# A change to a kernel

A Trainium2 kernel in Tile for eight cores. Each change is traced through the code before it is run; then its result is given, and at the end why.

## The inputs

From the reference program:

~~~python
D_MODEL = 1024
BATCH = 1
SEQ = 512
DEPTH = 2
N_HEADS = 8
Q_LORA = 256
KV_LORA = 128
QK_NOPE = 64
QK_ROPE = 32
QK_DIM = QK_NOPE + QK_ROPE
V_DIM = 64
ATTN_WIDTH = N_HEADS * V_DIM
ROPE_THETA = 10000.0
Q_BLOCK = 128
D_SSM = 512
GROUP_CH = 16
N_GROUPS = D_SSM // GROUP_CH
STATE = 64
DT_MIN = 0.001
DT_MAX = 0.1
D_FF = ((8 * D_MODEL + 3 * 256 - 1) // (3 * 256)) * 256
IN_COLS = Q_LORA + KV_LORA + QK_ROPE + D_SSM + 2 * D_MODEL
EPS = 1e-6
kernel_name = "mla_s5_gated_hybrid_encoder"
~~~

The reference program's inputs, by name, type and shape, before any split over the cores:

~~~text
x: bfloat16 [1, 512, 1024]
norm1_g: bfloat16 [2, 1024]
w_in: bfloat16 [2, 1024, 2976]
q_lat_g: bfloat16 [2, 256]
w_uq: bfloat16 [2, 256, 768]
kv_lat_g: bfloat16 [2, 128]
w_uk: bfloat16 [2, 128, 512]
w_uv: bfloat16 [2, 128, 512]
q_norm_g: bfloat16 [2, 96]
k_norm_g: bfloat16 [2, 96]
w_attn_up: bfloat16 [2, 512, 1024]
ssm_lam_re: bfloat16 [2, 2, 32, 64]
ssm_lam_im: bfloat16 [2, 2, 32, 64]
ssm_log_dt: bfloat16 [2, 2, 32]
ssm_b_re: bfloat16 [2, 2, 32, 64, 16]
ssm_b_im: bfloat16 [2, 2, 32, 64, 16]
ssm_c_re: bfloat16 [2, 2, 32, 16, 64]
ssm_c_im: bfloat16 [2, 2, 32, 16, 64]
ssm_d: bfloat16 [2, 512]
w_glu: bfloat16 [2, 512, 2048]
w_o: bfloat16 [2, 1024, 1024]
norm2_g: bfloat16 [2, 1024]
w_ffn_gate: bfloat16 [2, 1024, 2816]
w_ffn_up: bfloat16 [2, 1024, 2816]
w_ffn_down: bfloat16 [2, 2816, 1024]
~~~

## The kernel

This version passes the check below. Parts that the changes do not touch are left out, as marked.

~~~python
import math
from contextlib import ExitStack
import ml_dtypes
import numpy as np
import concourse.bass as bass
from concourse import mybir
ALU = mybir.AluOpType
AF = mybir.ActivationFunctionType
AX = mybir.AxisListType
BF = mybir.dt.bfloat16
F32 = mybir.dt.float32
FH = mybir.dt.float16
# ... lines 13 to 15 left out
NL = 2
SEQ = 512
FF = 352
FT = (128, 128, 96)
# ... lines 20 to 36 left out
def _consts():
# ... lines 38 to 54 left out
    ch = 8.0 * np.arange(64)
    kv = np.concatenate([np.arange(9), ch, np.arange(9)[::-1], ch]).astype(np.float32)
# ... lines 57 to 60 left out
    cf = np.concatenate([pair, np.tile(kv, (128, 1)), sg, 2 * math.pi * (1 - 1e-6) * sg[:, 1:2]], 1).astype(np.float32)
# ... lines 62 to 66 left out
    return ident, cb, cf, rope
def kernel(tc, ins, outs):
    nc = tc.nc
    V, S, T, D = nc.vector, nc.scalar, nc.tensor, nc.sync
# ... lines 71 to 82 left out
    P = InOrder()
# ... lines 84 to 89 left out
    with ExitStack() as es:
# ... lines 91 to 93 left out
        wk = es.enter_context(tc.sbuf_pool(name="wk", bufs=1))
        ps = es.enter_context(tc.psum_pool(name="ps", bufs=3))
        def mm(nm):
            return ps.tile([128, 512], F32, name=nm, tag="mm", bufs=3)
        def sm(nm, shape=(128, 512), dt=F32):
            return ps.tile(list(shape), dt, name=nm, tag="sm", bufs=3)
        def bb(nm, shape=(128, 512), dt=F32):
            return ps.tile(list(shape), dt, name=nm, tag="bb", bufs=2)
# ... lines 102 to 116 left out
        for ch in range(2):
            D.dma_start(out=xb[ch * 64:ch * 64 + 64, :], in_=ins["x"][0][:, ch * 512:ch * 512 + 512])
        cf = cp.tile([128, cf_np.shape[1]], F32, name="cf")
        S.dma_start(out=cf[:], in_=cf_d[:])
# ... lines 121 to 124 left out
        P.dma_start(out=ldt[:], in_=ins["ssm_log_dt"][:, :, :].rearrange("l d g -> (l d g)").partition_broadcast(128))
# ... lines 126 to 135 left out
        pair = cf[:, 0:128]
        kv = [cf[:, 128:201], cf[:, 201:274]]
        sgn = cf[:, 274:275]
        sgn2 = cf[:, 275:276]
        s2pi = cf[:, 276:277]
        glat = cp.tile([128, NL, 256], BF, name="glat")
        qkg = cp.tile([128, NL, 2, 96], BF, name="qkg")
        ropet = cp.tile([128, 64], F32, name="ropet")
        gx = wk.tile([128, 512], BF, name="gx", tag="a1")
        g2 = wk.tile([2, 2, NL, 512], BF, name="g2", tag="ya")
        gT = cp.tile([128, 2, NL, 8], F32, name="gT")
        wlat, wug, wuq, wuk, wuv, wau, wgl, wo, wfu, wfd = ({} for _ in range(10))
        def wsl(l):
            return ins["w_in"][l].rearrange("(k p) c -> p k c", p=128)
        def load_lat(l, h):
            if h == 0:
                wlat[l] = wp.tile([128, 8, 416], BF, name=f"wlat{l}", tag="wlat")
            return [D.dma_start(out=wlat[l][:, h * 4:h * 4 + 4, :], in_=wsl(l)[:, h * 4:h * 4 + 4, 0:416])]
# ... lines 154 to 160 left out
        def load_u(l):
            t = wug[l] = wp.tile([128, 8, 320], BF, name=f"wug{l}", tag="wug")
            return [D.dma_start(out=t[:, :, 0:64], in_=wsl(l)[:, :, bass.ds(pid * 64 + 416, 64)])]
# ... lines 164 to 167 left out
        def load_br(l):
# ... lines 169 to 172 left out
            t = wau[l] = wp.tile([128, 4, 128], BF, name=f"wau{l}", tag="wau")
            return r + [D.dma_start(out=t[:], in_=ins["w_attn_up"][l].rearrange("(p j) c -> p j c", j=4))]
        def load_o(l):
            t = wo[l] = wp.tile([128, 8, 1024], BF, name=f"wo{l}", tag="wo")
            wsrc = ins["w_o"][l].rearrange("(k p) c -> p k c", p=128)
            return [D.dma_start(out=t[:, h * 2:h * 2 + 2], in_=wsrc[:, h * 2:h * 2 + 2]) for h in range(4)]
        def load_f(l):
            t = wfu[l] = wp.tile([128, 8, 2, FF], BF, name=f"wfu{l}", tag="wfu")
            r = []
            for h in range(2):
                for z, nm in enumerate(("w_ffn_gate", "w_ffn_up")):
                    wsrc = ins[nm][l].rearrange("(k p) c -> p k c", p=128)
                    for ch in range(2):
                        k0 = ch * 4 + h * 2
# ... lines 187 to 191 left out
        def load_gx():
            for ch in range(2):
                D.dma_start(out=gx[ch * 64:ch * 64 + 64, :], in_=ins["norm1_g"][0:1, ch * 512:ch * 512 + 512].partition_broadcast(64))
        def load_g2():
            for n, nm in enumerate(("norm1_g", "norm2_g")):
                D.dma_start(out=g2[:, n], in_=ins[nm][:, :].rearrange("l (c f) -> c l f", c=2))
        def behind(dmas, mm_):
            for d in dmas:
                tc.add_manual_dep(d.ins, mm_.ins.name,
                                  mybir.DependencyInfo(mybir.DependencyClass.Sync, mybir.DependencyReason.DATA))
        load_gx()
        load_lat(0, 0)
        pid = D.partition_id()
        load_lat(0, 1)
# ... lines 206 to 211 stand in the diff
            D.dma_start(out=cin[:, :, z, :], in_=ins[nm][:, :, :, :, :].rearrange("l d g c p -> (g c) (l d) p"))
        D.dma_start(out=ropet[:], in_=rope_d[bass.ds(pid * 128, 128), :])
# ... lines 214 to 220 stand in the diff
        cg = cp.tile([128, NL, 2, 32], F32, name="cg")
        sgt = cp.tile([128, NL, 2, 32], F32, name="sgt")
        def rope_tables(l, E):
            for z in range(2):
                E.tensor_tensor(cg[:, l, z, :], ropet[:, 0:32], qkg[:, l, z, 64:96], op=ALU.mult)
                E.tensor_tensor(sgt[:, l, z, 0:16], ropet[:, 32:48], qkg[:, l, z, 80:96], op=ALU.mult)
                E.tensor_tensor(sgt[:, l, z, 16:32], ropet[:, 48:64], qkg[:, l, z, 64:80], op=ALU.mult)
        st = {}
        bpad = cp.tile([128, 8, 240], FH, name="bpad")
        V.memset(bpad[:], 0.0)
        lam = cp.tile([128, 2, 16], F32, name="lam")
        dt = cp.tile([128, 16], F32, name="dt")
        are = cp.tile([128, 16], F32, name="are")
# ... lines 234 to 238 left out
        def tab_lam():
            plam = bb("plam", (128, 2, 16), BF)
# ... lines 241 to 253 left out
        def tab_small(l):
# ... lines 255 to 260 left out
            V.tensor_scalar(r9[:], t9[:], MAGIC, MAGIC, op0=ALU.add, op1=ALU.subtract)
            V.tensor_tensor(t9[:], t9[:], r9[:], op=ALU.subtract)
            sin9 = st["sin9"] = cp.tile([128, 8, 9], F32, name=f"sin9{l}", tag="sin9")
            S.activation(r9[:], t9[:], AF.Sin, scale=math.pi)
            S.activation(sin9[:], t9[:], AF.Sin, scale=2 * math.pi * (1 - 1e-6))
# ... lines 266 to 281 left out
        def tab_rnd(l, E):
            turn, rnd = st["turn"], st["rnd"]
            E.tensor_scalar(rnd[:], turn[:], MAGIC, MAGIC, op0=ALU.add, op1=ALU.subtract)
            E.tensor_tensor(turn[:], turn[:], rnd[:], op=ALU.subtract)
        def tab_sin(l):
            turn, rnd = st["turn"], st["rnd"]
            sinR = st["sinR"] = cp.tile([128, 8, 64], FH, name=f"sinR{l}", tag="sinR")
            S.activation(rnd[:], turn[:], AF.Sin, scale=math.pi)
            S.activation(sinR[:], turn[:], AF.Sin, scale=s2pi)
            S.activation(rnd[:], rnd[:], AF.Square)
        def tab_cos(l):
            mag = st["mag"]
            cos9 = st["cos9"] = cp.tile([128, 8, 9], F32, name=f"cos9{l}", tag="cos9")
            V.tensor_scalar(cos9[:], st["r9"][:], -2.0, 1.0, op0=ALU.mult, op1=ALU.add)
# ... lines 296 to 299 left out
        def tab_rot(l):
            cosR = st["cosR"] = cp.tile([128, 8, 64], FH, name=f"cosR{l}", tag="cosR")
            if l == 0:
                S.activation(cosR[:], st["rnd"][:], AF.Copy, scale=-2.0, bias=1.0)
            else:
                P.tensor_scalar(cosR[:], st["rnd"][:], -2.0, 1.0, op0=ALU.mult, op1=ALU.add)
        def tab_den(l):
# ... lines 307 to 311 left out
            V.tensor_tensor(den[:], den[:], dn2[:], op=ALU.add)
            V.reciprocal(den[:], den[:])
        def tab_b(l, E, mid=None):
# ... lines 315 to 330 left out
            E.tensor_tensor(cre[:], cre[:], tq[:], op=ALU.add)
# ... lines 332 to 337 left out
        def tab_bb(l):
# ... lines 339 to 349 left out
            V.tensor_tensor(bb1[:], bb1[:], tb[:], op=ALU.add)
# ... lines 351 to 353 left out
        def tab_in(z):
            if z == 0:
                st["pb"] = bb("pb", (128, 2, 16, 16), BF)
# ... lines 357 to 366 left out
        def tab_c0():
            pc = st["pc"] = bb("pc", (128, 2, 4, 64), BF)
# ... lines 369 to 371 left out
        def tab_c1(nms):
            pc = st["pc"]
            for nm, z, sc in (("c1", 0, sgn2), ("c2", 1, -1.0), ("c1s", 0, -1.0), ("c2s", 1, sgn)):
                if nm in nms:
                    t = st[nm] = cp.tile([128, 16, 16], BF, name=nm)
                    S.activation(t[:].rearrange(fl), pc[:, z].rearrange(fl), AF.Copy, scale=sc)
        def tab_d():
            pcd = bb("pcd", (128, 8), BF)
            T.transpose(pcd[:], din[:].rearrange(fl), ident[0:8, 0:8])
            st["pcd"] = pcd
        S1, TG, GA, GB = {}, {}, {}, {}
        dgc = cp.tile([128, 8, 128], BF, name="dgc")
        def tab_dg(l):
            for g in range(4):
                if l == 0:
                    S.activation(dgc[:, g, :], ident, AF.Copy, scale=dcol[:, g:g + 1])
                else:
                    P.tensor_scalar_mul(dgc[:, l * 4 + g, :], ident, dcol[:, l * 4 + g:l * 4 + g + 1])
        def tab_wb(l, z, E, ds=range(2)):
# ... lines 391 to 396 left out
            for d in ds:
                ks = slice(7, None, -1) if d == 0 else slice(8, 0, -1)
                E.tensor_tensor(t[:, d * 4:d * 4 + 4], pw_[:, d * 4:d * 4 + 4, ks].unsqueeze(3).to_broadcast(s4),
                                bb_[:, :, d * 4:d * 4 + 4].rearrange("p c a -> p a c").unsqueeze(2).to_broadcast(s4), op=ALU.mult)
        def tab_wsum(l, E):
            E.tensor_tensor(st["wb"][:], st["wt0"][:], st["wt1"][:], op=ALU.add)
        def tab_s1(l):
            wb = st["wb"]
            s1 = S1[l] = cp.tile([128, 8, 128], FH, name=f"s1_{l}", tag="s1_")
            pS = bb(f"pS{l}", (128, 8, 128), FH)
            for dg in range(8):
                T.transpose(pS[:, dg, :], wb[:, dg].rearrange(fl), identh[:])
            st["pS"] = pS
        def tab_s1c(l):
            S.copy(S1[l][:], st["pS"][:])
        GSP = {"a": ("c1", "c2", ALU.add, GA), "b": ("c2s", "c1s")}
        def tab_gm(l, nm, z, E):
            t = st[f"g{nm}{z}"] = cp.tile(sh9, FH, name=f"gt{z}{nm}_{l}", tag=f"gt{z}{nm}")
            c = st[GSP[nm][z]]
            GB[(l, nm, z)] = t
            r = []
            for ds in (slice(0, 4), slice(4, 8)) if E is P else (slice(0, 8),):
                sh = [128, ds.stop - ds.start, 9, 16]
                r.append(E.tensor_tensor(t[:, ds], (st["pr"], st["pi"])[z][:, ds].unsqueeze(3).to_broadcast(sh),
                                         c[:, l * 8 + ds.start:l * 8 + ds.stop].unsqueeze(2).to_broadcast(sh), op=ALU.mult))
            return r
        def tab_ga(l, nm, E):
            _, _, op, dst = GSP[nm]
            t = dst[l] = cp.tile(sh9, FH, name=f"g{nm}{l}", tag=f"g{nm}")
            E.tensor_tensor(t[:], st[f"g{nm}0"][:], st[f"g{nm}1"][:], op=op)
# ... lines 427 to 433 stand in the diff
                for ti in range(8):
                    bpf = bpad[:, g, (7 - ti) * 16:(7 - ti) * 16 + 128]
                    bpb = bpad[:, 4 + g, (7 - ti) * 16:(7 - ti) * 16 + 128]
                    T.matmul(pT[:, o + ti * 16:o + 128], lhsT=bpf, rhs=ga[:, g, 0:8 - ti, :].rearrange(fl), start=(ti == 0), stop=False)
                    if ti == 0:
                        T.matmul(pT[:, o:o + 128], lhsT=ident, rhs=dgc[:, l * 4 + g, :], start=False, stop=False)
                    T.matmul(pT[:, o:o + (ti + 1) * 16], lhsT=bpb, rhs=ga[:, 4 + g, 8 - ti:9, :].rearrange(fl), start=False, stop=(ti == 7))
        def tab_tg(l):
            tg = TG[l] = cp.tile([128, 4, 128], FH, name=f"tg{l}", tag="tg")
            S.copy(tg[:].rearrange(fl), st["pT"][:])
        def split(src, nm, tag, shape, eng=None):
            hi = wk.tile(shape, FH, name=f"{nm}hi", tag=f"{tag}hi")
# ... lines 446 to 453 left out
        def warm(n):
# ... lines 455 to 457 left out
            dm = mm(f"warm{nwarm[0]}")
            for _ in range(n):
                T.matmul(dm[:], lhsT=xb[:, 0:128], rhs=xb[:], start=True, stop=True)
        def spare(pt_, n):
            for _ in range(n):
                T.matmul(pt_[:, 256:512], lhsT=xb[:, 0:128], rhs=xb[:, 0:256], start=True, stop=True)
        def fill(w):
            w() if callable(w) else warm(w)
        def norm(xr, n, l, nm, prec, w=(0, 0)):
# ... lines 467 to 470 left out
            pss = sm(f"pss{nm}")
            T.matmul(pss[:, 0:1], lhsT=pair, rhs=ss[:], start=True, stop=True)
            ms = wk.tile([128, 1], F32, name=f"ms{nm}", tag="ms")
            V.tensor_scalar(ms[:], pss[:, 0:1], 1.0 / 1024, EPS, op0=ALU.mult, op1=ALU.add)
# ... lines 475 to 479 left out
            if prec:
                V.tensor_copy(identh[:], ident)
                x32 = wk.tile([128, 512], F32, name=f"x32{nm}", tag="zs")
# ... lines 483 to 485 left out
            def tr(z, src, h):
                hs = slice(h * 256, h * 256 + 256)
                ov = owns[z][:].rearrange("p k r -> p (k r)")
                pt = sm(f"pt{nm}{z}{h}", (128, 256), FH)
                for b in range(2):
                    T.transpose(pt[:, b * 128:b * 128 + 128], src[:, h * 256 + b * 128:h * 256 + b * 128 + 128], identh[:])
                V.tensor_copy(ov[:, hs], pt[:])
                return ov[:, hs]
# ... lines 494 to 514 left out
        class Deferred:
            def __init__(self, n, l, nm, rs, s_prev, base):
# ... lines 517 to 524 left out
                self.hs = wk.tile([128, 1], F32, name=f"hs{nm}", tag="dhs", bufs=2)
                P.tensor_scalar_mul(self.hs[:], self.s[:], 0.5)
                self.bs = base
            def base(self):
                self.x = wk.tile([128, 512], F32, name=f"xs{self.nm}", tag="xsc")
                S.activation(self.x[:], self.bs[:], AF.Copy, scale=self.s[:])
            def add(self, p0, p1, cs, src):
                V.scalar_tensor_tensor(self.x[p0:p1, cs], src, self.hs[p0:p1], self.x[p0:p1, cs], op0=ALU.mult, op1=ALU.add)
# ... lines 533 to 536 left out
            def half(self, h):
                ks = slice(h * 4, h * 4 + 4)
                pt = ps.tile([128, 4, 64], F32, name=f"pt{self.nm}{h}", tag="mm", bufs=3)
                for b in range(2):
                    T.transpose(pt[:, b * 2:b * 2 + 2].rearrange("p a b -> p (a b)"),
                                self.x[:, h * 256 + b * 128:h * 256 + b * 128 + 128], identf[:])
                V.tensor_tensor(self.own[:, ks], pt[:], gT[:, self.n, self.l, ks].unsqueeze(2).to_broadcast([128, 4, 64]), op=ALU.mult)
            def send(self, h):
                ov = self.own[:].rearrange("p k r -> p (k r)")
                bcast(self.allx[h][:], ov[:, h * 256:h * 256 + 256], "R p f -> S p R f", False, f"x{h}")
# ... lines 547 to 551 left out
            def rms(self):
                nm = self.nm
                pss = sm(f"pss{nm}")
                for h in range(2):
                    m_ = T.matmul(pss[:, 0:1], lhsT=pair, rhs=self.ss[:, h:h + 1], start=(h == 0), stop=(h == 1))
                ms = wk.tile([128, 1], F32, name=f"ms{nm}", tag="ms")
                V.tensor_scalar(ms[:], pss[:, 0:1], 1.0 / 1024, self.es[:], op0=ALU.mult, op1=ALU.add)
                rs = self.rs = wk.tile([128, 1], F32, name=f"rs{nm}", tag="rs")
                P.tensor_tensor(rs[:], ms[:], mhalf[:, 0:1], op=ALU.pow)
                return m_
            def factor(self):
                nm = self.nm
                dg = wk.tile([64, 64], F32, name=f"dg{nm}", tag="dgf")
                V.tensor_scalar_mul(dg[:], identf[0:64, 0:64], self.rs[0:64])
                pc_ = self.pc = sm(f"pcr{nm}")
                T.matmul(pc_[:, 0:64], lhsT=ones[:], rhs=dg[:], start=True, stop=True)
# ... lines 568 to 571 left out
            def factor_send(self):
# ... lines 573 to 575 left out
                self.cf = self.c[:].rearrange("p r f -> p (r f)")
# ... lines 577 to 581 left out
        KORD = [(b * 2 + ch, ch * 4 + b) for b in range(4) for ch in range(2)]
        W = {"n1": (6, 6), "n2": (7, 7), "lat1": 3, "wo": 9, "ffn": 12}
# ... lines 584 to 589 left out
        for l in range(NL):
# ... lines 591 to 593 left out
            else:
                owns, allx = [nd.own], nd.allx
            pl = (mm if l else sm)(f"pl{l}")
            no = len(owns)
            def lat_mm(z, ks, first, last):
                own = owns[z]
                for i, (kx, kw) in enumerate(ks):
                    st_, sp_ = first and i == 0, last and i == len(ks) - 1
                    T.matmul(pl[0:64, 0:256], lhsT=own[:, kx, :], rhs=wlat[l][:, kw, 0:256], start=st_, stop=sp_)
                    m_ = T.matmul(pl[64:128, 0:160], lhsT=own[:, kx, :], rhs=wlat[l][:, kw, 256:416], start=st_, stop=sp_)
                return m_
            if l == 0:
# ... lines 606 to 613 left out
                nf = Deferred(1, 0, "f0", rs1, None, xr)
                nf.base()
# ... lines 616 to 619 left out
            else:
                nd.rms()
                mlat = lat_mm(0, KORD, True, True)
                nd.factor()
            t_br = load_br(l)
            pu = (mm if l else bb)(f"pu{l}")
            def u_mm(i0, i1):
                for i, (kx, kw) in list(enumerate(KORD))[i0:i1]:
                    m_ = T.matmul(pu[0:64, :], lhsT=wug[l][:, kw, 0:64], rhs=xk(allx, kx), start=(i == 0), stop=(i == 7))
                return m_
            tgate, pgts = {}, {}
            def gate(z, i0=0, i1=8):
                if i0 == 0:
                    pgts[z] = (mm, sm)[z](f"pgt{l}{z}")
# ... lines 634 to 647 stand in the diff
            lscr = wk.tile([128, 256], BF, name=f"lscr{l}", tag="lscr")
            lss = wk.tile([128, 2], F32, name=f"lss{l}", tag="lss")
            krp = wk.tile([128, 32], F32, name=f"krp{l}", tag="krp")
            krs = wk.tile([128, 1], F32, name=f"krs{l}", tag="krs")
            lms = wk.tile([128, 2], F32, name=f"lms{l}", tag="lms")
            le = wk.tile([128, 2], F32, name=f"le{l}", tag="le")
            lrs = wk.tile([128, 2], F32, name=f"lrs{l}", tag="lrs")
            if l:
                rsx = wk.tile([128, 1], F32, name="rsx", tag="rsx")
                P.tensor_tensor(rsx[:], nd.rs[:], nd.rs[:], op=ALU.mult)
            krr = wk.tile([128, 32], F32, name=f"krr{l}", tag="krr")
            lat32 = wk.tile([128, 256], F32 if prec else FH, name=f"lat32{l}", tag="y2" if prec else "lath")
            if prec:
                V.memset(lat32[64:128, 128:256], 0.0)
            for rows, cols, n in ((slice(0, 64), slice(0, 256), 256), (slice(64, 128), slice(0, 128), 128)):
                if l == 0:
                    V.tensor_tensor(lat32[rows, 0:n], pl[rows, cols], glat[rows, l, 0:n], op=ALU.mult)
                else:
                    V.scalar_tensor_tensor(lat32[rows, 0:n], pl[rows, cols], nd.rs[rows], glat[rows, l, 0:n], op0=ALU.mult, op1=ALU.mult)
            for rows in (slice(0, 64), slice(64, 128)):
                V.tensor_copy(krr[rows], pl[64:128, 128:160])
            lparts = split(lat32[:], f"lat{l}", "lat", [128, 256], V) if prec else [lat32]
            S.activation(lscr[64:128, 0:128], pl[64:128, 0:128], AF.Square, scale=128 ** -0.5, accum_out=lss[64:128, 1:2])
            S.activation(lscr[0:64], pl[0:64, 0:256], AF.Square, scale=1.0 / 16, accum_out=lss[0:64, 0:1])
            P.tensor_copy(lss[0:64, 1:2], lss[64:128, 1:2])
            P.tensor_copy(lss[64:128, 0:1], lss[0:64, 0:1])
            def lat_rs():
                if l == 0:
                    P.tensor_scalar_add(lms[:], lss[:], EPS)
                else:
                    P.tensor_scalar(lms[:], lss[:], rsx[:], EPS, op0=ALU.mult, op1=ALU.add)
                P.tensor_tensor(lrs[:], lms[:, 1:2].to_broadcast([128, 2]), ph[:], op=ALU.pow)
                P.tensor_tensor(le[:], lms[:], e96[:], op=ALU.mult)
            if l:
                nd.factor_row()
                nd.factor_send()
# ... lines 684 to 686 left out
            for z, lp in enumerate(lparts):
                plt = sm(f"plt{l}{z}", (128, 2, 64), FH)
                plt2 = ps.tile([128, 64], FH, name=f"plu{l}{z}", tag="mm", bufs=3)
# ... lines 690 to 699 left out
            else:
                P.tensor_scalar(krp[:], krr[:], nd.rs[:], lrs[:, 0:1], op0=ALU.mult, op1=ALU.mult)
                for h in range(2):
                    hs = slice(h * 256, h * 256 + 256)
                    V.scalar_tensor_tensor(xr[:, hs], dsums[h][:, hs], 0.5, x2[:, hs], op0=ALU.mult, op1=ALU.add)
# ... lines 705 to 707 left out
            def k_rope():
# ... lines 709 to 711 left out
                P.tensor_tensor(kr1[:], kr1[:], ktmp[:], op=ALU.add)
# ... lines 713 to 715 left out
            pk = sm(f"pk{l}")
            pq = sm(f"pq{l}")
            pv = sm(f"pv{l}")
# ... lines 719 to 722 left out
            for z, latT in enumerate(latTs):
                for k in range(2):
                    for hh in range(2):
                        T.matmul(pq[hh * 64:hh * 64 + 64, 0:384], lhsT=latT[:, k],
                                 rhs=wuq[l][:, k, hh * 384:hh * 384 + 384],
                                 start=(z == 0 and k == 0), stop=(z == no - 1 and k == 1))
            T.matmul(pv[0:64, :], lhsT=latTs[0][:, 2], rhs=wuv[l][:], start=True, stop=True)
            qst = wk.tile([128, 8], F32, name=f"qst{l}", tag="qst")
            qrs = wk.tile([128, 8], F32, name=f"qrs{l}", tag="qrs")
            qscr = wk.tile([128, 640], F32, name=f"qscr{l}", tag="zs")
            S.activation(qscr[:, 384:640], pk[:, 0:256], AF.Square)
            S.activation(qscr[:, 0:384], pq[:, 0:384], AF.Square)
            S.activation(lscr[:, 0:32], krp[:], AF.Square, accum_out=krs[:])
# ... lines 736 to 742 stand in the diff
                tab_in(1)
                tab_c0()
                tab_d()
                gate(0, 0, 4)
            vs = wk.tile([64, 512], FH, name=f"vs{l}", tag="vs")
# ... lines 748 to 755 stand in the diff
            V.reduce_sum(qst[:, 4:8], qscr[:, 384:640].rearrange("p (h d) -> p h d", h=4), axis=AX.X)
            V.tensor_scalar(qst[:, 4:8], qst[:, 4:8], krs[:], 1.0 / 96, op0=ALU.add, op1=ALU.mult)
            V.tensor_scalar_add(qst[:, 4:8], qst[:, 4:8], le[:, 1:2])
            P.tensor_tensor(qrs[:, 4:8], qst[:, 4:8], mhalf[:, 4:8], op=ALU.pow)
            V.reduce_sum(qst[:, 0:4], qscr[:, 0:384].rearrange("p (h d) -> p h d", h=4), axis=AX.X)
            V.tensor_scalar_add(qst[:, 0:4], qst[:, 0:4], le[:, 0:1])
            P.tensor_tensor(qrs[:, 0:4], qst[:, 0:4], mhalf[:, 0:4], op=ALU.pow)
            if l == 0:
                rope_tables(0, V)
                k_rope()
            ut = wk.tile([64, 512], FH, name=f"ut{l}", tag="ut")
            if l == 0:
                S.copy(ut[:], pu[0:64, :])
                tab_in(2)
                tab_c1(("c1", "c2"))
                tab_rnd(0, V)
                tab_sin(0)
                tab_rot(0)
                tab_c1(("c2s", "c1s"))
                S.copy(dcol[:], st["pcd"][:])
# ... lines 776 to 784 stand in the diff
                tab_gm(1, "b", 0, P)
            def ssm_shuffle():
                pug = bb(f"pug{l}")
                for g in range(4):
                    for tau in range(8):
                        T.matmul(pug[:, g * 64:g * 64 + 64], lhsT=eg[0:64, g, (7 - tau) * 16:(7 - tau) * 16 + 128],
                                 rhs=ut[:].rearrange("p (n t) -> p t n", t=8)[:, tau, :], start=(tau == 0), stop=(tau == 7))
                return pug
            qd = F32 if prec else FH
            k1 = wk.tile([128, 4, 64], F32, name=f"k1{l}", tag="k1")
            V.tensor_tensor(k1[:], pk[:, 0:256].rearrange("p (h d) -> p h d", h=4),
                            qkg[:, l, 1, 0:64].unsqueeze(1).to_broadcast([128, 4, 64]), op=ALU.mult)
# ... lines 797 to 805 left out
            kqp = {}
            def kq_split(nm):
                kqp[nm] = split(kqf[nm][:], f"{nm}f{l}", f"{nm}s", [128, 4, 96]) if prec else [kqf[nm]]
            def kq_send(nm):
                parts = kqp[nm]
                np_ = len(parts)
                ksend = wk.tile([96, 2, 4, np_, 64], FH, name=f"{nm}snd{l}", tag=f"{nm}snd")
                for y, qp in enumerate(parts):
                    pqk = sm(f"p{nm}{l}{y}", (128, 4, 2, 64), FH)
                    for j in range(4):
                        T.transpose(pqk[0:96, j].rearrange(fl), qp[:, j, :], identh[:])
                    dst = ksend[:, :, :, y, :].rearrange("p h j r -> p j h r")
                    if y == 0 and nm == "q" and l == 0:
                        V.tensor_copy(dst, pqk[0:96])
                    else:
                        kqp[nm + "c"] = S.copy(dst, pqk[0:96])
# ... lines 822 to 833 stand in the diff
            if l == 0:
                tab_wsum(0, V)
# ... lines 836 to 858 stand in the diff
                    for l2 in range(NL):
                        for b in range(4):
# ... lines 861 to 879 stand in the diff
            behind((t_o[2:] if l == 0 else t_br) + t_f[:8], mpz)
            cR = st["cosR"][:].rearrange(fl)
            sR = st["sinR"][:].rearrange(fl)
            za = wk.tile([128, 512], FH, name=f"za{l}", tag="za")
            zb = wk.tile([128, 512], FH, name=f"zb{l}", tag="zb")
            zs = wk.tile([128, 512], FH, name=f"zs{l}", tag="zsh")
            zc = wk.tile([128, 8, 64], FH, name=f"zc{l}", tag="zc")
            zn = wk.tile([128, 8, 64], FH, name=f"zn{l}", tag="zn")
            pSs, pes, oas, oTs = {}, {}, [], []
            def att_s(t):
                pS_ = pSs[t] = mm(f"pS_{l}{t}")
                terms = [(0, 0)] if not prec else [(0, 0), (0, 1), (1, 0)]
                for ti, (qa, ka) in enumerate(terms):
                    m_ = T.matmul(pS_[:], lhsT=qT[:, qa, 2 * t:2 * t + 2, :].rearrange(fl),
# ... lines 894 to 897 left out
            def att_x(t):
# ... lines 899 to 903 left out
                pes[t] = [pe, sme]
            def att_n(t):
                rse = wk.tile([128, 1], F32, name=f"rse{l}{t}", tag="rse", bufs=4)
                V.reciprocal(rse[:], pes[t][1][:])
                dgs = wk.tile([128, 128], FH, name=f"dgs{l}{t}", tag="dgs", bufs=2)
                V.tensor_scalar_mul(dgs[:], ident, rse[:])
                pes[t].append(dgs)
            def att_p(t):
                pe, _, dgs = pes[t]
                pp = sm(f"pp{l}{t}")
                for kq in range(4):
                    T.matmul(pp[:, kq * 128:kq * 128 + 128], lhsT=pe[:, kq * 128:kq * 128 + 128],
                             rhs=dgs[:], start=True, stop=True)
                pes[t].append(pp)
            def att_c(t):
                pT_ = wk.tile([128, 512], FH, name=f"pT_{l}{t}", tag="pT_", bufs=2)
                S.copy(pT_[:], pes[t][3][:])
                pes[t].append(pT_)
# ... lines 922 to 928 stand in the diff
                oT = oTs[-1]
                V.tensor_copy(oT[:, (t % 2) * 128:(t % 2) * 128 + 128], po[0:64, 0:128])
                if t % 2:
                    oa = wk.tile([128, 4, 256], FH, name=f"oa{l}{t // 2}", tag=f"oa{t // 2}")
# ... lines 933 to 941 stand in the diff
            V.tensor_tensor_scan(zs[:], st["dec"][:].rearrange(fl), za[:], 0.0, op0=ALU.mult, op1=ALU.add)
            V.tensor_tensor(zc[:].rearrange(fl), zs[:], cR, op=ALU.mult)
            V.tensor_tensor(zn[:].rearrange(fl), zs[:], sR, op=ALU.mult)
            att_s(0)
            if l == 0:
                tab_t(0, range(4))
                tab_tg(0)
            att_s(1)
# ... lines 950 to 957 stand in the diff
                T.matmul(py[:, o:o + 64], lhsT=TG[l][:, g, :], rhs=ug[:, g, :], start=True, stop=False)
                for ti, (tab, zz) in enumerate(((ga, zc), (GB[(l, "b", 0)], zn), (GB[(l, "b", 1)], zn))):
                    T.matmul(py[:, o + 1:o + 64], lhsT=tab[:, g, 1:9, :].rearrange(fl), rhs=zz[:, g, 0:63], start=False, stop=False)
                    T.matmul(py[:, o:o + 63], lhsT=tab[:, 4 + g, 0:8, :].rearrange(fl), rhs=zz[:, 4 + g, 62::-1],
                             start=False, stop=(ti == 2))
            att_s(2)
            y2 = wk.tile([128, 256], F32, name=f"y2{l}", tag="y2")
            S.activation(y2[:], py[:, 0:256], AF.Square)
            att_x(1)
            V.tensor_scalar(y2[:], y2[:], 0.044715, 1.0, op0=ALU.mult, op1=ALU.add)
            V.tensor_tensor(y2[:], y2[:], py[:, 0:256], op=ALU.mult)
# ... lines 969 to 974 stand in the diff
            V.scalar_tensor_tensor(yg[:].rearrange(fl), y2[:], 1.0, py[:, 0:256], op0=ALU.add, op1=ALU.mult)
# ... lines 976 to 983 stand in the diff
                    T.matmul(pyv[:, tau, :], lhsT=ft[:, tau, (3 - g) * 16:(3 - g) * 16 + 64], rhs=yg[:, g, :],
                             start=(g == 0), stop=(g == 3))
# ... lines 986 to 997 stand in the diff
            att_c(2)
# ... lines 999 to 1005 stand in the diff
            pz = [bb(f"pzz{l}0"), bb(f"pzz{l}1"), sm(f"pzz{l}2")]
            a1 = wk.tile([128, 512], FH, name=f"a1{l}", tag="a1")
            mT = wk.tile([128, 8, 64], FH, name=f"mT{l}", tag="mT")
            tz = wk.tile([128, 512], FH, name=f"tz{l}", tag="tz")
            b1 = wk.tile([128, 512], FH, name=f"b1{l}", tag="b1")
            c1 = wk.tile([128, 512], FH, name=f"c1_{l}", tag="xl")
            HS = [slice(0, 256), slice(256, 512)]
            for j in range(4):
                T.matmul(pz[0][:], lhsT=wgl[l][:, j, 0:128], rhs=ya[:, j, :], start=(j == 0), stop=(j == 3))
            V.tensor_tensor(c1[:], tgate[1][:], pz[0][:], op=ALU.mult)
            for h in range(2):
                for j in range(4):
                    T.matmul(pz[1 + h][:, HS[h]], lhsT=wgl[l][:, j, 128:256], rhs=ya[:, j, HS[h]], start=(j == 0), stop=(j == 3))
                S.activation(tz[:, HS[h]], pz[1 + h][:, HS[h]], AF.Tanh, scale=0.25)
# ... lines 1020 to 1028 stand in the diff
            mA = wk.tile([128, 8, 64], FH, name=f"mA{l}", tag="mA")
            bcast(mA[:], mT[:], "R p S f -> S p R f", True, "m")
            if l + 1 < NL:
                rope_tables(l + 1, P)
                tab_mag(l + 1)
# ... lines 1034 to 1053 stand in the diff
            for h in range(2):
                hs = slice(h * 256, h * 256 + 256)
                V.scalar_tensor_tensor(x2[:, hs], pw[h][:, hs], 0.5, xr[:, hs], op0=ALU.mult, op1=ALU.add)
            warm(4)
            nf.rms()
            warm(4)
            if l + 1 < NL:
                nd = Deferred(0, l + 1, "a1", nf.rs, nf.s, x2)
            def ffn_tables():
                tab_small(l + 1)
                tab_rnd(l + 1, V)
                tab_den(l + 1)
                tab_sin(l + 1)
# ... lines 1067 to 1069 left out
                nd.base()
# ... lines 1071 to 1077 left out
            pgu = [[(mm, bb)[f](f"pgu{l}{f}{z}") for z in range(2)] for f in range(2)]
            def up(pt_, f, z, i0, i1):
                for i, (kx, kw) in list(enumerate(KORD))[i0:i1]:
                    m_ = T.matmul(pt_[0:FT[f], :], lhsT=wfu[l][:, kw, z, f * 128:f * 128 + FT[f]], rhs=xk(allx2, kx),
                                  start=(i == 0), stop=(i == 7))
                return m_
            for f in range(2):
                for z in range(2):
                    m_ = up(pgu[f][z], f, z, 0, 4)
                    if f == 0 and z == 0:
                        mark0 = m_
                        nf.factor()
                        nf.factor_row()
                        nf.factor_send()
                        nf.column()
                        if l + 1 < NL:
                            ffn_tables()
            tts, gcs = [], []
            def f_g(f):
# ... lines 1097 to 1099 left out
                V.tensor_tensor(gc[0:fw], pgu[f][0][0:fw], nf.cf[0:fw], op=ALU.mult)
                S.activation(tt[0:fw], gc[0:fw], AF.Tanh, scale=0.5)
                tts.append(tt)
                gcs.append(gc)
            def f_t(f):
                fw = FT[f]
                V.scalar_tensor_tensor(gcs[f][0:fw], tts[f][0:fw], 1.0, gcs[f][0:fw], op0=ALU.add, op1=ALU.mult)
# ... lines 1107 to 1115 left out
            pgu.append([mm(f"pgu{l}20")])
# ... lines 1117 to 1121 left out
            if l + 1 < NL:
                behind(load_qkv(l + 1) + load_u(l + 1) + load_gates(l + 1) + load_o(l + 1), mark0)
                tab_rot(l + 1)
                tab_dec(l + 1)
                tab_gm(l + 1, "a", 0, P)
                tab_gm(l + 1, "a", 1, P)
            f_t(1)
            f_h(1)
            pgu[2].append(mm(f"pgu{l}21"))
            up(pgu[2][1], 2, 1, 0, 8)
            f_g(2)
            if l + 1 < NL:
# ... lines 1134 to 1137 left out
            dsums = [sm(f"dsum{l}{h}") for h in range(2)]
            last = l + 1 == NL
# ... lines 1140 to 1144 left out
            def down(p):
                n, c0 = p // 2, p * 256
                dp = wk.tile([128, 4, 256], FH, name=f"dp{l}{p}", tag="dp", bufs=3)
                pds = [(mm if q < 2 else bb)(f"pd{l}{p}{q}") for q in range(4)]
# ... lines 1149 to 1156 left out
                for q in range(4):
                    dmm(q, (2,) if p == 0 else (0, 1, 2))
                    if q % 2 == 0 and not (q == 2 and not last and p in (1, 2)):
                        V.tensor_scalar_mul(dp[:, q], pds[q][:, 0:256], nf.col[:, q:q + 1])
                    else:
                        S.activation(dp[:, q], pds[q][:, 0:256], AF.Copy, scale=nf.col[:, q:q + 1])
                da = das[p] = wk.tile([128, 4, 256], FH, name=f"da{l}{p}", tag="da", bufs=3)
                bcast(da[:].rearrange(fl), dp[:].rearrange(fl), "R (S i) f -> S (R i) f", True, f"d{p}", own=da[:], i=16)
            def dsm(p):
                n, c0 = p // 2, (p % 2) * 256
                hn, cs = slice(n * 64, n * 64 + 64), slice(c0, c0 + 256)
# ... lines 1168 to 1170 left out
                if not last:
                    nd.add(n * 64, n * 64 + 64, cs, dsum[hn, cs])
                else:
                    V.scalar_tensor_tensor(xo[hn, cs], dsum[hn, cs], 0.5, x2[hn, cs], op0=ALU.mult, op1=ALU.add)
            def fin(p):
                    n, c0 = p // 2, (p % 2) * 256
                    hn, cs = slice(n * 64, n * 64 + 64), slice(c0, c0 + 256)
# ... lines 1178 to 1181 left out
            if last:
                xaw = wp.tile([128, 8, 1024], BF, name="xaw", tag="wo")
# ... lines 1184 to 1192 left out
                    fin(p)
            else:
                down(0)
                tab_wb(l + 1, 0, V, (1,))
                down(2)
                tab_wsum(l + 1, V)
                down(1)
                tab_ga(l + 1, "a", V)
                dsm(0)
                down(3)
                nd.alloc()
                dsm(2)
                nd.half(0)
# ... lines 1206 to 1212 stand in the diff
                nd.square(1)
~~~

## The check

Each version is built for the chip and then run in the instruction-level simulator with its race detector on. The run must end, and the outputs must be finite and agree with the reference within bounds. A version can fail by a data race, a semaphore race, a deadlock, NaN or inf, wrong values, a read of memory that it has not written, or a refusal by the build. The simulator fills memory that was never written with NaN and refuses most reads of bytes that still belong to an earlier tile. Tile gives a tile its slot at its first write; tiles of one tag take their slots in the order in which the code first writes them, while other ready work may be reordered; a deadlock over slots is found when the kernel is built.

## Change 1, to the kernel above

~~~diff
--- before.py
+++ after.py
@@ -206,6 +206,7 @@
         D.dma_start(out=glat[0:64], in_=ins["q_lat_g"][:, :].partition_broadcast(64))
         D.dma_start(out=glat[64:128, :, 0:128], in_=ins["kv_lat_g"][:, :].partition_broadcast(64))
         load_qkv(0)
+        load_u(0)
         cin = cp.tile([64, 4, 3, 64], BF, name="cin")
         din = cp.tile([8, 8, 16], BF, name="din")
         for z, nm in ((0, "ssm_c_re"), (1, "ssm_c_im"), (2, "ssm_c_re")):
@@ -214,7 +215,6 @@
         D.dma_start(out=qkg[:, :, 0, :], in_=ins["q_norm_g"][:, :].partition_broadcast(128))
         D.dma_start(out=qkg[:, :, 1, :], in_=ins["k_norm_g"][:, :].partition_broadcast(128))
         D.dma_start(out=din[:], in_=ins["ssm_d"][:, :].rearrange("l (g c) -> (l g) c", c=16).unsqueeze(1).to_broadcast([8, 8, 16]))
-        load_u(0)
         D.dma_start(out=cb[:], in_=cb_d[:])
         xr = xb
         identh = cp.tile([128, 128], FH, name="identh")
@@ -427,7 +427,7 @@
         def tab_t(l, gs):
             ga = GA[l]
             if gs[0] == 0:
-                st["pT"] = (bb if l else sm)(f"pT{l}")
+                st["pT"] = (mm if l else sm)(f"pT{l}")
             pT = st["pT"]
             for g in gs:
                 o = g * 128
@@ -634,14 +634,13 @@
                 for i, (kx, kw) in list(enumerate(KORD))[i0:i1]:
                     m_ = T.matmul(pgts[z][:], lhsT=wug[l][:, kw, 64 + z * 128:192 + z * 128], rhs=xk(allx, kx), start=(i == 0), stop=(i == 7))
                 return m_
-            def gate_t(z):
+            gss = {}
+            def gate_v(z):
+                gs = gss[z] = wk.tile([128, 512], F32, name=f"gs{z}", tag="zs")
+                V.tensor_tensor(gs[:], pgts[z][:], nd.cf, op=ALU.mult)
+            def gate_s(z):
                 t_ = tgate[z] = wk.tile([128, 512], FH, name=f"tg{l}{z}", tag=f"tgate{z}")
-                if l == 0:
-                    S.activation(t_[:], pgts[z][:], AF.Tanh, scale=0.5)
-                else:
-                    gs = wk.tile([128, 512], F32, name=f"gs{z}", tag="zs")
-                    V.tensor_tensor(gs[:], pgts[z][:], nd.cf, op=ALU.mult)
-                    S.activation(t_[:], gs[:], AF.Tanh, scale=0.5)
+                S.activation(t_[:], gss[z][:] if l else pgts[z][:], AF.Tanh, scale=0.5)
             def gate_u(z):
                 t_ = tgate[z]
                 V.tensor_scalar(t_[:], t_[:], 1.0, (1.0, 0.25)[z], op0=ALU.add, op1=ALU.mult)
@@ -736,7 +735,7 @@
             if l:
                 u_mm(4, 8)
                 tab_s1(1)
-                gate(0, 0, 6)
+                tab_t(1, (0, 1))
             else:
                 t_o = load_o(0)
                 behind(t_o[:2], u_mm(0, 8))
@@ -748,8 +747,6 @@
             S.activation(vs[:], pv[0:64, :], AF.Copy, scale=lrs[0:64, 1:2])
             if l:
                 tab_s1c(l)
-                tab_t(1, (2, 3))
-                tab_tg(l)
             vt = wk.tile([128, 4, 64], FH, name=f"vt{l}", tag="vt")
             bcast(vt[:].rearrange("p q f -> p (q f)"), vs[:], "R (q i) (S f) -> S (R i) (q f)", True, "v",
                   own=vt[:], q=4, i=16, f=64)
@@ -776,9 +773,10 @@
                 tab_dg(0)
                 tab_bb(0)
                 tab_wb(0, 1, V, (0,))
+                tab_gm(0, "a", 0, P)
                 tab_wb(0, 1, P, (1,))
                 tab_wb(0, 0, V, (0,))
-                tab_gm(0, "a", 0, P)
+                tab_gm(0, "b", 0, P)
             else:
                 V.tensor_tensor(ut[:], pu[0:64, :], nd.cf[0:64], op=ALU.mult)
                 nf = Deferred(1, l, f"f{l}", nd.rs, nd.s, xr)
@@ -822,12 +820,20 @@
                 kt = wk.tile([96, np_, 8, 64], FH, name=f"{nm}t{l}", tag=f"{nm}t")
                 bcast(kt[:], ksend[:].rearrange("p h j z f -> p (h j) z f"), "R p S z f -> S p z R f", True, f"{nm}t")
                 return kt
+            def state_mm():
+                pz1 = bb(f"pz1{l}")
+                pz2 = bb(f"pz2{l}")
+                for dg in range(8):
+                    o = slice(dg * 64, dg * 64 + 64)
+                    ur = ug[:, dg % 4, :] if dg < 4 else ug[:, dg % 4, ::-1]
+                    T.matmul(pz1[:, o], lhsT=S1[l][:, dg, 0:128], rhs=ur, start=True, stop=True)
+                    T.matmul(pz2[0:64, o], lhsT=S1[l][:, dg, 64:128], rhs=ur, start=True, stop=True)
+                    mpz = T.matmul(pz2[64:128, o], lhsT=S1[l][:, dg, 0:64], rhs=ur, start=True, stop=True)
+                return pz1, pz2, mpz
             pug = ssm_shuffle()
             ug = wk.tile([128, 4, 64], FH, name=f"ug{l}", tag="ug")
             if l:
                 S.copy(ug[:].rearrange(fl), pug[:, 0:256])
-                gate(0, 6, 8)
-                gate(1, 0, 2)
             else:
                 tab_wb(0, 0, V, (1,))
             kq_split("k")
@@ -836,23 +842,28 @@
             kT = kq_send("k")
             if l:
                 behind(tab_gm(1, "b", 1, P), kqp["kc"])
+                pz1, pz2, mpz = state_mm()
+                tab_t(1, (2, 3))
+                tab_tg(l)
+                gate(0)
             else:
-                tab_gm(0, "a", 1, P)
+                behind(tab_gm(0, "b", 1, P), kqp["kc"])
                 S.copy(ug[:].rearrange(fl), pug[:, 0:256])
                 tab_s1(0)
-                tab_s1c(0)
                 gate(0, 4, 8)
+                gate(1, 0, 4)
+                pz1, pz2, mpz = state_mm()
             V.tensor_tensor(q1[:, :, 64:96], pqv[:, :, 64:96], cg[:, l, 0, :].unsqueeze(1).to_broadcast([128, 4, 32]), op=ALU.mult)
             V.tensor_tensor(qtmp[:, :, 0:16], pqv[:, :, 80:96], sgt[:, l, 0, 0:16].unsqueeze(1).to_broadcast([128, 4, 16]), op=ALU.mult)
             V.tensor_tensor(qtmp[:, :, 16:32], pqv[:, :, 64:80], sgt[:, l, 0, 16:32].unsqueeze(1).to_broadcast([128, 4, 16]), op=ALU.mult)
             V.tensor_tensor(q1[:, :, 64:96], q1[:, :, 64:96], qtmp[:], op=ALU.add)
             V.tensor_tensor(qf[:], q1[:], qrs[:, 0:4].unsqueeze(2).to_broadcast([128, 4, 96]), op=ALU.mult)
+            if l == 0:
+                tab_gm(0, "a", 1, V)
             kq_split("q")
             if l == 0:
-                gate(1, 0, 4)
+                tab_s1c(0)
                 qT = kq_send("q")
-                tab_gm(0, "b", 0, P)
-                tab_gm(0, "b", 1, P)
                 V.tensor_copy(identf[:], ident)
                 pg2 = sm("pg2", (128, 2, NL, 4, 2))
                 for n in range(2):
@@ -861,19 +872,10 @@
                             T.matmul(pg2[:, n, l2, b], lhsT=g2[:, n, l2, b * 128:b * 128 + 128], rhs=ident[0:2, 0:2], start=True, stop=True)
                 V.tensor_copy(gT[:].rearrange("p n l k -> p (n l k)"), pg2[:].rearrange("p n l b c -> p (n l b c)"))
                 tab_ga(0, "a", V)
-            pz1 = bb(f"pz1{l}")
-            pz2 = bb(f"pz2{l}")
-            for dg in range(8):
-                o = slice(dg * 64, dg * 64 + 64)
-                ur = ug[:, dg % 4, :] if dg < 4 else ug[:, dg % 4, ::-1]
-                T.matmul(pz1[:, o], lhsT=S1[l][:, dg, 0:128], rhs=ur, start=True, stop=True)
-                T.matmul(pz2[0:64, o], lhsT=S1[l][:, dg, 64:128], rhs=ur, start=True, stop=True)
-                mpz = T.matmul(pz2[64:128, o], lhsT=S1[l][:, dg, 0:64], rhs=ur, start=True, stop=True)
             if l:
-                gate(1, 2, 6)
                 qT = kq_send("q")
                 nf.base()
-                mpz = gate(1, 6, 8)
+                mpz = gate(1)
             else:
                 gate(1, 4, 8)
             t_f = load_f(l)
@@ -922,7 +924,7 @@
             def att_o(t):
                 po = sm(f"po{l}{t}")
                 for kq in range(4):
-                    T.matmul(po[0:64, 0:128], lhsT=vt[:, kq, :], rhs=pes[t][4][:, kq * 128:kq * 128 + 128],
+                    m_ = T.matmul(po[0:64, 0:128], lhsT=vt[:, kq, :], rhs=pes[t][4][:, kq * 128:kq * 128 + 128],
                              start=(kq == 0), stop=(kq == 3))
                 if t % 2 == 0:
                     oTs.append(wk.tile([64, 256], FH, name=f"oT{l}{t // 2}", tag="oT", bufs=2))
@@ -933,9 +935,10 @@
                     bcast(oa[:].rearrange("p j f -> p (j f)"), oT[:], "R (i j) f -> S (R i) (j f)", False, f"o{t // 2}",
                           own=oa[:], j=4, i=16)
                     oas.append(oa)
+                return m_
             if l == 0:
-                gate_t(0)
-                gate_t(1)
+                gate_s(0)
+                gate_s(1)
             V.tensor_tensor(za[:], pz1[:], cR, op=ALU.mult)
             V.tensor_tensor(zb[:], pz2[:], sR, op=ALU.mult)
             V.tensor_tensor(za[:], za[:], zb[:], op=ALU.add)
@@ -950,8 +953,6 @@
             py = bb(f"py{l}")
             pyt = bb(f"pyt{l}")
             att_x(0)
-            if l:
-                gate_t(0)
             ga = GA[l]
             for g in range(4):
                 o = g * 64
@@ -969,6 +970,8 @@
             att_n(0)
             att_s(3)
             att_p(0)
+            if l:
+                gate_v(0)
             S.activation(y2[:], y2[:], AF.Tanh, scale=math.sqrt(2 / math.pi))
             att_c(0)
             yg = wk.tile([128, 4, 64], FH, name=f"yg{l}", tag="yg")
@@ -976,8 +979,8 @@
             att_x(2)
             att_n(1)
             if l:
-                gate_t(1)
-            spare(pyt, 3)
+                gate_s(0)
+            spare(pyt, 2)
             pyv = pyt[0:64, :].rearrange("p (n t) -> p t n", t=8)
             for tau in range(8):
                 for g in range(4):
@@ -986,12 +989,12 @@
             att_x(3)
             att_p(1)
             att_c(1)
-            att_n(2)
-            att_p(2)
             yt = wk.tile([64, 512], FH, name=f"yt{l}", tag="yt")
             V.tensor_copy(yt[:], pyt[0:64, :])
             ya = wk.tile([128, 4, 512], FH, name=f"ya{l}", tag="ya")
             bcast(ya[:].rearrange("p j f -> p (j f)"), yt[:], "R (i j) f -> S (R i) (j f)", False, "y", own=ya[:], j=4, i=16)
+            att_n(2)
+            att_p(2)
             att_o(0)
             att_n(3)
             att_o(1)
@@ -999,7 +1002,10 @@
             att_p(3)
             att_c(3)
             att_o(2)
-            att_o(3)
+            behind(t_f[8:], att_o(3))
+            if l:
+                gate_v(1)
+                gate_s(1)
             gate_u(0)
             gate_u(1)
             pa = [mm(f"pa{l}{h}") for h in range(2)]
@@ -1020,9 +1026,7 @@
                 V.scalar_tensor_tensor(b1[:, HS[h]], tz[:, HS[h]], 1.0, c1[:, HS[h]], op0=ALU.add, op1=ALU.mult)
             for h in range(2):
                 for j in range(4):
-                    m_ = T.matmul(pa[h][:, HS[h]], lhsT=wau[l][:, j, :], rhs=oas[h][:, j, :], start=(j == 0), stop=(j == 3))
-                if h == 0:
-                    behind(t_f[8:], m_)
+                    T.matmul(pa[h][:, HS[h]], lhsT=wau[l][:, j, :], rhs=oas[h][:, j, :], start=(j == 0), stop=(j == 3))
                 V.tensor_tensor(a1[:, HS[h]], tgate[0][:, HS[h]], pa[h][:, HS[h]], op=ALU.mult)
             V.tensor_tensor(mT[:].rearrange(fl), a1[:], b1[:], op=ALU.add)
             warm(W["wo"])
@@ -1034,20 +1038,26 @@
                 tab_turn(l + 1)
                 tab_dg(l + 1)
             pw = [sm(f"pw{l}{h}") for h in range(2)]
-            for h in range(2):
-                for k in range(8):
+            def pw_mm(h, ks):
+                for k in ks:
                     for ch in range(2):
-                        mpw = T.matmul(pw[h][ch * 64:ch * 64 + 64, h * 256:h * 256 + 256], lhsT=mA[:, k, :],
-                                       rhs=wo[l][:, k, ch * 512 + h * 256:ch * 512 + h * 256 + 256], start=(k == 0), stop=(k == 7))
-                        if h == 0 and k == 0 and ch == 0 and l + 1 < NL:
-                            behind(load_lat(l + 1, 0) + load_lat(l + 1, 1), mpw)
+                        m_ = T.matmul(pw[h][ch * 64:ch * 64 + 64, h * 256:h * 256 + 256], lhsT=mA[:, k, :],
+                                      rhs=wo[l][:, k, ch * 512 + h * 256:ch * 512 + h * 256 + 256], start=(k == 0), stop=(k == 7))
+                return m_
+            m_ = pw_mm(0, (0,))
+            if l + 1 < NL:
+                behind(load_lat(l + 1, 0) + load_lat(l + 1, 1), m_)
+            pw_mm(0, range(1, 8))
             x2 = sp.tile([128, 512], F32, name=f"x2{l}", tag="x2")
             nf.alloc()
-            for h in range(2):
-                hs = slice(h * 256, h * 256 + 256)
-                nf.add(0, 128, hs, pw[h][:, hs])
-                nf.half(h)
-                nf.send(h)
+            pw_mm(1, range(6))
+            nf.add(0, 128, slice(0, 256), pw[0][:, 0:256])
+            nf.half(0)
+            nf.send(0)
+            pw_mm(1, range(6, 8))
+            nf.add(0, 128, slice(256, 512), pw[1][:, 256:512])
+            nf.half(1)
+            nf.send(1)
             allx2 = nf.allx
             for h in range(2):
                 nf.square(h)
@@ -1206,7 +1216,6 @@
                 nd.send(0)
                 nd.square(0)
                 dsm(1)
-                tab_t(1, (0, 1))
                 dsm(3)
                 nd.half(1)
                 nd.send(1)
~~~

### Trace

1. Hunks in order.
 - 206/214: `load_u(0)` moves ahead of the `cin`, `qkg` and `din` DMAs.
 - 427: layer 1's `pT` goes from tag "bb" to tag "mm".
 - 634: `gate_t` is split into `gate_v` (Vector, tile `gs`, tag "zs") and `gate_s` (Scalar, tanh).
 - 736/748: `tab_t(1, (0, 1))` replaces `gate(0, 0, 6)`; `tab_t(1, (2, 3))` and `tab_tg` leave.
 - 776: the layer 0 "a"/"b" products on gpsimd are reordered.
 - 822: new `state_mm()` with `pz1`, `pz2` on tag "bb"; the layer 1 gate pieces leave.
 - 836: `state_mm()` is called in both branches; `tab_s1c(0)` moves.
 - 861: the old pz1/pz2 loop goes; `gate(1)` runs whole in layer 1.
 - 922 to 1020: `att_o` returns a matmul; `gate_v`/`gate_s` are spread; `att_n(2)`/`att_p(2)` move; `behind(t_f[8:], ...)` moves.
 - 1034: the `pw` loop becomes `pw_mm` pieces.
 - 1206: `tab_t(1, (0, 1))` leaves the FFN.

2. Does the early `load_u(0)` have its register? It reads `pid`. `pid = D.partition_id()` stands before `load_lat(0, 1)`, hence before the new call. Tile `wug0` has the same name and shape.

3. Are the names for the reordered products ready? `tab_gm(0, "b", 0, P)` reads `st["c2s"]`, made by `tab_c1(("c2s", "c1s"))`, printed earlier in the same branch. `behind(tab_gm(0, "b", 1, P), kqp["kc"])` needs "kc". In `kq_send("k")` the test `nm == "q"` is false, so `kqp[nm + "c"] = S.copy(...)` sets it. `tab_gm` returns a list, two instructions on gpsimd. `tab_gm(0, "a", 1, V)` comes before `tab_ga(0, "a", V)`, which reads it.

4. `state_mm()` at l = 0. What does it read, and who wrote it? Per trip:
 - `lhsT=S1[l][:, dg, 0:128]`, rhs `ur` from `ug`.
 - `S1[l][:, dg, 64:128]`, then `S1[l][:, dg, 0:64]`.
 `ug` is written by `S.copy(ug[:].rearrange(fl), pug[:, 0:256])`, a few lines before the call, so that operand is sound. The `::-1` view for dg 4 to 7 is the old one.

5. For S1[0], the writer has to be found. `tab_s1(0)` runs `s1 = S1[l] = cp.tile([128, 8, 128], FH, ...)`, which creates a handle and writes nothing. Its transposes go to `pS`: `T.transpose(pS[:, dg, :], ...)`. The only write is in `tab_s1c`: `S.copy(S1[l][:], st["pS"][:])`.

6. Order of the layer 0 calls after the change: `S.copy(ug...)`, `tab_s1(0)`, `gate(0, 4, 8)`, `gate(1, 0, 4)`, `pz1, pz2, mpz = state_mm()`. Then five Vector ops on q, `tab_gm(0, "a", 1, V)`, `kq_split("q")`, and only then `tab_s1c(0)`. Could an unseen line fill S1[0] in between? The tile exists only from `tab_s1(0)` on, and every line from there to `state_mm()` is printed: the two gates write `pgts` only. So none does.

7. Trips: dg = 0 reads S1[0][:, 0, 0:128], 256 bytes per partition, never written. dg = 4 reads block 4 against reversed `ug`, also unwritten. dg = 7 reads block 7 likewise. All 24 matmuls are traced before the copy. Could the scheduler move the copy ahead? Dependencies follow code order, so the copy that comes later is a write after a read and must follow these matmuls. There is no write for the matmuls to wait on, and Tile gives S1[0] a slot only at that later write. The first matmul thus has an operand with no contents, on every schedule.

8. A second consequence concerns tag "bb", with 2 slots. `pS0` holds one until `tab_s1c(0)` reads it. `pug0` frees the other after the `ug` copy, and `pz1` takes it. `pz2` then needs the slot of `pS0`, whose release waits on the copy, and the copy waits on all reads of S1[0], those beside `pz2` included. That is a cycle. Yet the first `pz1` matmul, with its unwritten operand, stands ahead of the first `pz2` write.

9. Layer 1 in comparison: `tab_s1c(l)` is printed after `vs`, well before `state_mm()`. There `pS1` is released, `pug1` by the `ug` copy, and `pz1`/`pz2` take the two "bb" slots.

10. Tag "mm" in layer 1, 3 slots: `pT1` is released by `tab_tg`; `pgt10` holds one until `gate_v(0)`. `pS_10` and `pS_11` take the other two; `pS_12` follows `att_x(0)` and `pS_13` follows `att_x(1)`, both earlier in the code. Three slots suffice.

11. Tag "sm" in layer 1: `pgt11` now stays until `gate_v(1)`, after `att_o(3)`. Two slots serve the rest: pp0 (freed by `att_c(0)`), pp1 (by `att_c(1)`), pp2, po0 (freed by the `oT` copy), po1 in po0's place, then `att_c(2)`, pp3, po2, po3. Each release precedes the need.

12. Tag "zs" with one buffer: gs0 is read by `gate_s(0)` before `gate_v(1)` writes gs1; `qscr` was reduced long before. Vector takes one PSUM input, `pgts[z]`, with `nd.cf`, the same pair as before.

13. `pw_mm`: half 0 runs k = 0, then 1 to 7; half 1 runs 0 to 5, then 6 and 7; `start=(k == 0)` and `stop=(k == 7)` each occur once per `ch`. The `ch` halves write PSUM partitions 0-63 and 64-127, different quadrants; the Trainium skill's PSUM page says the start flag clears bits per bank and written quadrant, so neither wipes the other.

14. Weighing: layers 1 and 0 outside the moved copy hold up. The deciding fault is certain: in layer 0 `state_mm()` reads S1[0] before `tab_s1c(0)` writes it. The slot cycle on "bb" comes from the same misplacement and could be what the build reports, but it is met one matmul later. The forecast is a read of memory never written, with a build-time deadlock as the runner-up.

Verdict before the run: it reads memory that it has not written, or goes out of bounds (chance of passing: 3 in 100).

### Result

The version deadlocked.

~~~text
concourse.bass_interp.DeadlockException: Deadlock detected!
Tile ya0_960 (needed by I-962, InstRemoteDMABroadcastHostgenTriggerAnt from kernel.py::508) is waiting for a slot of tag 'ya' of pool 'wk' (bufs=1); all of that tag's slots are held by g2_145.
Tile allxf01_1124 (needed by I-1157, InstRemoteDMABroadcastHostgenTriggerAnt from kernel.py::508) is waiting for a slot of tag 'allx1' of pool 'wk' (bufs=1); all of that tag's slots are held by allxa01_238.
Tile pz20_650 (needed by I-652, InstMatmult from kernel.py::830) is waiting for a slot of tag 'bb' of pool 'ps' (bufs=2); all of that tag's slots are held by pS0_631, pz10_649.
If the tiles on a line above must be live at the same time, raise bufs= for their tag or give some of them another tag.
Core 0, ins I-444, InstDMACopy from kernel.py::178 deadlocked waiting for instruction I-674, InstMatmult from kernel.py::831 to complete in instruction I-444
Core 0, ins I-445, InstDMACopy from kernel.py::178 deadlocked waiting for instruction I-674, InstMatmult from kernel.py::831 to complete in instruction I-445
Core 0, ins I-653, InstMatmult from kernel.py::831 deadlocked waiting for instruction I-652, InstMatmult from kernel.py::830 to start in instruction I-653
Core 0, ins I-654, InstMatmult from kernel.py::829 deadlocked waiting for instruction I-653, InstMatmult from kernel.py::831 to start in instruction I-654
Core 0, ins I-655, InstMatmult from kernel.py::830 deadlocked waiting for instruction I-652, InstMatmult from kernel.py::830 to start in instruction I-655
Core 0, ins I-655, InstMatmult from kernel.py::830 deadlocked waiting for instruction I-654, InstMatmult from kernel.py::829 to start in instruction I-655
Core 0, ins I-655, InstMatmult from kernel.py::830 deadlocked waiting for instruction I-653, InstMatmult from kernel.py::831 to start in instruction I-655
[cut]
~~~

## Trying a fix

Step 8 found it: `pz20_650`, needed by I-652, lacks a "bb" slot because `pS0_631` and `pz10_649` hold both. The late `tab_s1c(0)` set it off. The copy must precede `state_mm()`; next to `tab_s1(0)`, the early state matmuls stay. Layer 1 already has that order.

~~~diff
--- before.py
+++ after.py
@@ -851,4 +851,5 @@
                 S.copy(ug[:].rearrange(fl), pug[:, 0:256])
                 tab_s1(0)
+                tab_s1c(0)
                 gate(0, 4, 8)
                 gate(1, 0, 4)
@@ -863,5 +864,4 @@
             kq_split("q")
             if l == 0:
-                tab_s1c(0)
                 qT = kq_send("q")
                 V.tensor_copy(identf[:], ident)
~~~

With the copy first, S1[0] is written before its 24 reads and `pS0` gives its "bb" slot to `pz2`, while `pz1` takes that of `pug0`. In "sm", `pgt01` now starts while `pq0` is still live, leaving one slot; `pq0` frees before the q transposes. The "mm" and "zs" counts recounted for layer 1 hold. The remaining risk is a fault in left-out lines that the deadlock hid. Chance of passing: 87 in 100.

The patched version passed the check.

The run confirms that with the copy first the build gets through and the simulator's check passes; the patched version was not run on a chip. The patch cures the fault for the check and keeps the early `state_mm()`. It gives up the late place of `tab_s1c(0)`, behind `kq_split("q")`. Moving the layer 0 `state_mm()` call below that copy would be another place to mend. No hunk of change 1 was tested alone.

## Why change 1 failed

A tag's slot comes back only after the last use of the tile that holds it. So work that needs the slot must not be something that this last use has to follow. Here the last use of `pS0` is the copy in `tab_s1c(0)`. That copy writes S1[0], so it must follow the `state_mm()` matmuls traced before it that read S1[0], and those that write `pz2` wait for the slot of `pS0`, since `bufs=2` and `pz1` has the other. Before the change, `tab_s1c(0)` stood directly behind `tab_s1(0)`, and the loop over `pz1` and `pz2` came well after both. The message's other two slot lines, for `ya0_960` and `allxf01_1124`, went away with the same patch, which touches neither tag.

On a chip. The build stops while the instructions are being ordered, so no program exists and nothing reaches a chip.

On a chip. The build stops while the instructions are being ordered, so no program exists and nothing reaches a chip.

The trace in hindsight. Step 8 found the exact cycle. Its last sentence and step 14 then put it second, because the first `pz1` matmul "stands ahead of the first `pz2` write".

The order of the two matmuls is right, but the ranking drawn from it, and with it the verdict, was wrong. It assumed that both faults are met in one pass, in code order. The check as stated says that a slot deadlock is found when the kernel is built, while an unwritten read is caught by the simulator, which needs a finished program. The run bears this out: `pz10_649` already held its slot, so the ordering had got past the first `pz1` matmul, unwritten operand and all, without a refusal. With the cycle certain from the printed code, the deadlock had to rank above the read of unwritten memory.

The unwritten read of S1[0] named in steps 5 to 7 is real in the traced order, but the printed part of the message does not report it. The patched version has neither fault, since `tab_s1c(0)` there precedes `state_mm()`. The count of 24 matmuls (8 trips of 3) and the two "bb" slots are right.

To carry over. When a consumer moves ahead of the copy that makes its operand, check whether the consumer needs a slot, in PSUM or SBUF, that only this copy frees. If such a slot cycle is certain, rank it above a read of unwritten memory in the same lines, because the build meets it before any instruction is simulated.
